# Forward pass of a network mixing attention, expert retrieval, retention and convolution

A Trainium2 kernel in Tile, and a series of changes to it. Each change is traced through the code, then its result is given.

The kernel runs four phases in turn, `block1`, `peer`, `even` and `odd`, over 256 tokens with 2048 features. `dense` streams weights in plan order: `prep` loads a raw part by DMA, splits it into high and low halves in an "hl" tile, and TensorE adds three products for each slice of a part and each token block into PSUM. Evacuations, attention units and routing are Python generators; `tick` interleaves their code, and `later` holds a unit back until every earlier spawned evacuation has ended. In `peer`, gathered rows land in buffers from the `free` list, four of which borrow "hl" slots while `self.limit` holds back the weights of `even`. Order between engines comes from dependencies recorded on tile accesses, and a tile's slot is released after its last reader.

## The inputs

The reference program's inputs, by name, type and shape:

~~~text
x: float32 [1, 256, 2048]
w_in: float32 [1, 2048, 8512]
b_gate: float32 [1, 4096]
g_norm1: float32 [1, 2048]
g_cq: float32 [1, 768]
w_uq: float32 [1, 768, 1536]
g_ckv: float32 [1, 512]
w_ukv: float32 [1, 512, 2048]
w_o_mla: float32 [1, 1024, 2048]
lambda_qk: float32 [1, 4, 64]
g_subln: float32 [1, 128]
w_o_diff: float32 [1, 1024, 2048]
w_out: float32 [1, 2048, 2048]
g_norm2: float32 [1, 2048]
w_q_peer: float32 [1, 2048, 2048]
sub_keys: float32 [1, 2, 128, 128]
expert_u: float32 [1, 16384, 2048]
expert_v: float32 [1, 16384, 2048]
g_final: float32 [2048]
ev_norm_w_2: float32 [1, 2048]
ev_w_in_2: float32 [1, 2048, 8192]
ev_conv_w_2: float32 [1, 3, 1024]
ev_w_out_2: float32 [1, 2048, 2048]
od_norm_w_2: float32 [1, 2048]
od_w_in_2: float32 [1, 2048, 4608]
od_q_norm_w_2: float32 [1, 64]
od_k_norm_w_2: float32 [1, 64]
od_sinks_2: float32 [1, 32]
od_w_out_2: float32 [1, 2048, 2048]
~~~

## The kernel

This version passes the check below. Parts that the changes do not touch are left out, as marked.

~~~python
import math
from collections import deque
from contextlib import ExitStack
import numpy as np
import concourse.bacc as bacc
import concourse.bass as bass
import concourse.tile as tile
from concourse import mybir
from concourse.bass_utils import run_bass_kernel_spmd
from concourse.masks import make_identity
F32 = mybir.dt.float32
F32R = mybir.dt.float32r
F16 = mybir.dt.float16
U32 = mybir.dt.uint32
AF = mybir.ActivationFunctionType
ALU = mybir.AluOpType
AX = mybir.AxisListType
PSUM = bass.MemoryType.PSUM
P = 128
T = 256
D = 2048
EPS = 1e-6
NEG = -1e30
LAMBDA_INIT = 0.8 - 0.6 * math.exp(-0.3 * 0)
GAINS = [("g_norm1", 16), ("g_cq", 6), ("g_ckv", 4), ("g_norm2", 16), ("g_final", 16),
         ("ev_norm", 16), ("od_norm", 16), ("g_subln", 1)]
GOFF = {}
# ... lines 28 to 31 left out
NGAIN = _o
LOOK = 3
VLAG = 36
class Builder:
    def __init__(self, tc, d, ctx):
        self.tc, self.nc, self.d, self.ctx = tc, tc.nc, d, ctx
        pool = lambda name, bufs, **kw: ctx.enter_context(tc.tile_pool(name=name, bufs=bufs, **kw))
# ... lines 39 to 51 left out
        self.now = 0
        self.seq = 0
        self.plan = []
        self.ready = {}
        self.nprep = 0
        self.ncons = 0
    def slot(self, tag, shape, dt=F32, name=None):
        return self.sl.tile(shape, dt, tag=tag, name=name or tag)
    def pair(self, tag, dt, name):
        t = self.slot(tag, [P, 32, T], dt, name=name)
        return t[:, 0:16], t[:, 16:32]
    def ev(self, shape=(P, 512), dt=F32):
        return self.evp.tile(list(shape), dt, tag="ev", name="ev")
    def at(self, shape=(P, 512), dt=F32):
        return self.atp.tile(list(shape), dt, tag="at", name="at")
    def acc(self):
        return self.accp.tile([P, 512], F32, tag="acc", name="acc")
    def tr(self):
        return self.trp.tile([P, 512], F32, tag="tr", name="tr")
    def sd(self):
        return self.sdp.tile([P, 512], F32, tag="sd", name="sd")
    def small(self, n, tag, dt=F32, bufs=None):
        return self.smp.tile([P, n], dt, tag=tag, name=tag, **({"bufs": bufs} if bufs else {}))
    def add_plan(self, w):
        nb, kc, _, kk, n = w.shape
        step = 2 if n <= 512 else 1
        for b in range(nb):
            for c in range(kc):
                for k0 in range(0, kk, step):
                    self.plan.append((w[b, c][:, k0:min(kk, k0 + step)], min(step, kk - k0), n))
    def prep(self, upto):
        nc = self.nc
        while self.nprep < min(upto, self.limit, len(self.plan)):
            src, ks, n = self.plan[self.nprep]
            raw = self.rawp.tile([P, ks, n], F32, tag="raw", name="raw")
            nc.sync.dma_start(raw, src)
            hl = self.hlp.tile([P, 2, ks, n], F32R, tag="hl", name="hl")
            hi, lo = hl[:, 0], hl[:, 1]
            nc.scalar.activation(hi, raw, AF.Copy)
            nc.vector.tensor_tensor(lo, raw, hi.bitcast(F32), op=ALU.subtract)
            self.ready[self.nprep] = [(hi[:, k], lo[:, k]) for k in range(ks)]
            self.nprep += 1
    def next_part(self):
        self.prep(self.ncons + 1 + LOOK)
        parts = self.ready.pop(self.ncons)
        self.ncons += 1
        return parts
    def spawn(self, gen, label=""):
        if gen is None:
            return
        self.seq += 1
        self.advance([gen, 0, self.seq, label, True], new=True)
    def later(self, fn, label=""):
        self.seq += 1
        self.queue.append((fn, self.seq, label))
    def advance(self, task, new=False):
        try:
            wait = next(task[0])
            task[1] = self.now + (wait or 1)
            if new:
                self.tasks.append(task)
        except StopIteration:
            if not new:
                self.tasks.remove(task)
    def tick(self, rate=0.0):
        self.now += 1
        for task in list(self.tasks):
            if task[1] <= self.now:
                self.advance(task)
        self.credit = min(self.credit + rate, 2.0)
        while self.credit >= 1.0 and self.queue:
            fn, seq, label = self.queue[0]
            if any(t[2] < seq and t[4] for t in self.tasks):
                break
            self.credit -= 1.0
            self.queue.popleft()
            self.advance([fn(), 0, seq, label, False], new=True)
    def settle(self):
        while any(t[4] for t in self.tasks):
            self.tick()
    def flush(self, label=None):
        busy = lambda: (any(label is None or t[3] == label for t in self.tasks)
                        or any(label is None or l == label for _, _, l in self.queue))
        while busy():
            self.tick(1.0)
    def dense(self, w, lhs, evac, rate=0.5):
        nc = self.nc
        nb, kc, _, kk, n = w.shape
        for b in range(nb):
            accs = [self.acc() for _ in range(2)]
            k = 0
            while k < kc * kk:
                if b == 0 and k >= (kc - 1) * kk:
                    self.settle()
                for wh, wl in self.next_part():
                    for t in range(2):
                        xh, xl = lhs(k, t)
                        o = accs[t][:, :n]
                        nc.tensor.matmul(o, xh, wh, start=(k == 0), stop=False)
                        nc.tensor.matmul(o, xh, wl, start=False, stop=False)
                        nc.tensor.matmul(o, xl, wh, start=False, stop=(k == kc * kk - 1))
                    k += 1
                self.tick(rate)
                if self.hook:
                    self.hook()
            for t in range(2):
                self.spawn(evac(b, t, accs[t][:, :n]))
    def rsqrt(self, out, ss, n, div, mul=None):
        nc = self.nc
        v = self.small(n, "rs_v")
        y = self.small(n, "rs_y")
        q = self.small(n, "rs_q")
        nc.vector.tensor_scalar(v, ss, 1.0 / div, EPS, op0=ALU.mult, op1=ALU.add)
        nc.gpsimd.tensor_tensor(y, v, self.mhalf[:, :n], op=ALU.pow)
        nc.vector.tensor_tensor(q, y, y, op=ALU.mult)
        nc.vector.tensor_tensor(q, q, v, op=ALU.mult)
        nc.vector.tensor_scalar(q, q, -0.5, 1.5, op0=ALU.mult, op1=ALU.add)
        if mul is None:
            nc.vector.tensor_tensor(out, y, q, op=ALU.mult)
        else:
            nc.vector.scalar_tensor_tensor(out, y, mul, q, op0=ALU.mult, op1=ALU.mult)
    def transpose4(self, row, n=4):
        ps = self.tr()
        for j in range(n):
            self.nc.tensor.transpose(ps[:, j * P:(j + 1) * P], row[:, j * P:(j + 1) * P], self.ident)
        return ps.rearrange("p (k t) -> p k t", t=P)[:, :n]
    def split_evac(self, ps, hi, lo, gain=None, scale=1.0, row_gain=None):
        nc = self.nc
        n = ps.shape[1]
        if gain is not None:
            u = self.at([P, n, P])
            nc.vector.tensor_tensor(u, ps, gain.unsqueeze(2).to_broadcast([P, n, P]), op=ALU.mult)
# ... lines 184 to 207 left out
    def rope_combine(self, m1, m2, half, out):
# ... lines 209 to 212 left out
        nc.vector.tensor_tensor(out[:, :, 1], a[:, :, 1], b[:, :, 0], op=ALU.add)
    def softmax_bank(self, ps, nh, W, mask, scale, sink=None):
        nc = self.nc
        s = self.at([P, nh, W])
        pv = ps.rearrange("p (h w) -> p h w", w=W)
        if isinstance(scale, float):
            nc.vector.scalar_tensor_tensor(s, pv, scale, mask.unsqueeze(1).to_broadcast([P, nh, W]),
                                           op0=ALU.mult, op1=ALU.add)
        else:
            for h in range(nh):
                nc.vector.scalar_tensor_tensor(s[:, h], pv[:, h], scale[h], mask, op0=ALU.mult, op1=ALU.add)
        nm = self.small(nh, "sm_nm")
        sm = self.small(nh, "sm_s")
        if sink is None:
            nc.vector.tensor_reduce(nm, s, axis=AX.X, op=ALU.max, negate=True)
        else:
            mx = self.small(nh, "sm_mx")
            nc.vector.tensor_reduce(mx, s, axis=AX.X, op=ALU.max)
            nc.vector.tensor_tensor(mx, mx, sink, op=ALU.max)
            nc.vector.tensor_scalar(nm, mx, -1.0, None, op0=ALU.mult)
        for h in range(nh):
            nc.scalar.activation(s[:, h], s[:, h], AF.Exp, bias=nm[:, h:h + 1], accum_out=sm[:, h:h + 1])
        if sink is not None:
            es = self.small(nh, "sm_es")
            nc.vector.tensor_tensor(es, sink, nm, op=ALU.add)
            nc.scalar.activation(es, es, AF.Exp)
            nc.vector.tensor_tensor(sm, sm, es, op=ALU.add)
        rr = self.small(nh, "sm_r")
        nc.vector.reciprocal(rr, sm)
        return s, rr
    def p_transposed(self, p, n=4):
        flat = p.rearrange("p h w -> p (h w)")
        ps = self.tr()
        for j in range(n):
            self.nc.tensor.transpose(ps[:, j * P:(j + 1) * P], flat[:, j * P:(j + 1) * P], self.ident)
        pT = self.at([P, n, P])
        self.nc.scalar.activation(pT, ps.rearrange("p (k t) -> p k t", t=P)[:, :n], AF.Copy)
        return pT
    def load(self, tile_, src):
        self.nc.gpsimd.dma_start(tile_, src)
    def cload(self, name, shape, dt=F32, pool=None):
        t = (pool or self.cst).tile(shape, dt, tag=name, name=name)
        self.load(t, self.d[name])
        return t
    def bload(self, name, n, pool=None):
        t = (pool or self.cst).tile([P, n], F32, tag=name, name=name)
        self.load(t, self.d[name].to_broadcast([P, n]))
        return t
    def build(self):
        nc, d = self.nc, self.d
        for w in ("w_ckvq", "w_kr", "w_ukv", "w_uq", "w_dqkv", "w_gate", "w_oa", "w_out1", "w_qp"):
            if w == "w_oa":
                wa, wb = d["w_oa"], d["w_ob"]
                for b in range(4):
                    for ww in (wa, wb):
                        self.add_plan(ww[b:b + 1])
            else:
                self.add_plan(d[w])
        self.limit = len(self.plan)
        for w in ("ev_in", "ev_out", "od_in", "od_out"):
            self.add_plan(d[w])
        cst = self.cst
        self.mhalf = cst.tile([P, 8], F32, tag="mhalf", name="mhalf")
        nc.gpsimd.memset(self.mhalf, -0.5)
        self.ident = cst.tile([P, P], F32, tag="ident", name="ident")
        make_identity(nc, self.ident)
        wz = cst.tile([P, 512], F16, tag="wz", name="wz")
        nc.vector.memset(wz, 0.0)
        wp = self.sd()
        for _ in range(14):
            nc.tensor.matmul(wp, wz[:, :P], wz, start=True, stop=True)
        self.block1()
        self.peer()
        self.even()
        self.odd()
    def stat_sum(self, ss4, tag):
        out = self.cst.tile([P, 2], F32, tag=tag + "_ss", name=tag + "_ss")
        self.nc.vector.tensor_reduce(out, ss4, axis=AX.X, op=ALU.add)
        return out
    def block1(self):
        nc, d, cst = self.nc, self.d, self.cst
        ph = ExitStack()
        ppool = ph.enter_context(self.tc.tile_pool(name="ph1", bufs=1))
        self.atp = ph.enter_context(self.tc.tile_pool(name="at1", bufs=8))
        gains = cst.tile([P, NGAIN], F32, tag="gains", name="gains")
        nc.sync.dma_start(gains, d["gains"])
        G = lambda n: gains[:, GOFF[n]:GOFF[n] + dict(GAINS)[n]]
# ... lines 300 to 303 left out
        for c in range(4):
            xt = xt_all[:, 4 * c:4 * c + 4]
            nc.sync.dma_start(xt, d["xT"][:, 4 * c:4 * c + 4])
            for k in range(4):
                g = G("g_norm1")[:, 4 * c + k:4 * c + k + 1]
                nc.scalar.activation(h1h[:, 4 * c + k], xt[:, k], AF.Copy, scale=g)
                nc.vector.scalar_tensor_tensor(h1l[:, 4 * c + k], xt[:, k], g, h1h[:, 4 * c + k].bitcast(F32),
                                               op0=ALU.mult, op1=ALU.subtract)
            self.prep(2 * c + 1)
        self.prep(9)
        ss1 = cst.tile([P, 2], F32, tag="ss1", name="ss1")
# ... lines 315 to 319 left out
        r1 = cst.tile([P, 2], F32, tag="r1", name="r1")
# ... lines 321 to 327 left out
        lq = ppool.tile([P, 4, 64], F32, tag="lq", name="lq")
        self.load(lq.rearrange("p a b -> p (a b)"), d["lambda_qk"].to_broadcast([P, 256]))
        lp = ppool.tile([P, 2, 64], F32, tag="lp", name="lp")
        lqv = lq.rearrange("p (a b) c -> p a b c", b=2)
        nc.vector.tensor_tensor(lp, lqv[:, :, 0], lqv[:, :, 1], op=ALU.mult)
        ls = ppool.tile([P, 2], F32, tag="ls", name="ls")
        nc.vector.tensor_reduce(ls, lp, axis=AX.X, op=ALU.add)
        nc.scalar.activation(ls, ls, AF.Exp)
        nlam = ppool.tile([P, 1], F32, tag="nlam", name="nlam")
# ... lines 337 to 341 left out
        cgain = cst.tile([P, 10], F32, tag="cgain", name="cgain")
        nc.vector.tensor_copy(cgain[:, 0:4], G("g_ckv"))
        nc.vector.tensor_copy(cgain[:, 4:10], G("g_cq"))
        ssl = cst.tile([P, 2, 3], F32, tag="ssl", name="ssl")
        rkv = cst.tile([P, 2], F32, tag="rkv", name="rkv")
        rq = cst.tile([P, 2], F32, tag="rq", name="rq")
# ... lines 348 to 375 left out
        sq = cst.tile([P, 2], F32, tag="sq", name="sq")
        nc.vector.tensor_tensor(sq, ssl[:, :, 1], ssl[:, :, 2], op=ALU.add)
        self.rsqrt(rq, sq, 2, 768)
        def to_T(row, dst, n, t):
            tp = self.transpose4(row, n)
            nc.vector.tensor_copy(dst[:, :, t * P:(t + 1) * P], tp)
# ... lines 382 to 405 left out
        def mla_unit(t, h0, nh):
            W = P * (t + 1)
            q = slice(t * P, (t + 1) * P)
            def go():
                ps = self.sd()
                for i in range(nh):
                    h = h0 + 2 * i
                    o = ps[:, i * W:(i + 1) * W]
                    hf = slice((h % 2) * 64, (h % 2) * 64 + 64)
                    nc.tensor.matmul(o, qnT[:, h, q], knT[:, h, :W], start=True, stop=False)
                    nc.tensor.matmul(o, qrT[hf, h // 2, q], krT[hf, :W], start=False, stop=True)
                p, rr = self.softmax_bank(ps, nh, W, maskA[t], 192.0 ** -0.5)
                nc.vector.tensor_tensor(p, p, rr.unsqueeze(2).to_broadcast([P, nh, W]), op=ALU.mult)
                yield 4
                pT = self.p_transposed(p)
                yield 1
                po = self.sd()
                for i in range(nh):
                    h = h0 + 2 * i
                    for k in range(t + 1):
                        nc.tensor.matmul(po[:, i * P:(i + 1) * P], vM[:, k, h * P:(h + 1) * P], pT[:, i * (t + 1) + k],
                                         start=(k == 0), stop=(k == t))
                self.split_evac(po[:, :nh * P].rearrange("p (k t) -> p k t", t=P),
                                oTh[:, h0:h0 + 2 * nh - 1:2, q], oTl[:, h0:h0 + 2 * nh - 1:2, q])
            return go
        for h0 in (0, 1):
            self.later(mla_unit(0, h0, 4), "mla")
        for h0 in (0, 1, 4, 5):
            self.later(mla_unit(1, h0, 2), "mla")
        dqk = self.slot("D", [P, 16, T], name="dqk")
        dv = ppool.tile([P, 2, 1024], F32, tag="dv", name="dv")
        def ev_dqkv(b, t, ps):
            if b < 4:
                row = self.ev()
                nc.scalar.activation(row, ps, AF.Copy, scale=r1[:, t:t + 1])
                rr = self.ev()
                self.rope(row, 8, 32, cos64[:, t], sin64[:, t],
                          rr.rearrange("p (h s d) -> p h s d", h=8, s=2))
                yield 2
                to_T(rr, dqk[:, 4 * b:4 * b + 4], 4, t)
            else:
                nc.scalar.activation(dv[:, t, (b - 4) * 512:(b - 3) * 512], ps, AF.Copy, scale=r1[:, t:t + 1])
        self.dense(d["w_dqkv"], h1, ev_dqkv, rate=0.2)
        self.flush("mla")
        dq, dk = dqk[:, 0:8], dqk[:, 8:16]
        dss = {}
        dpo = {}
        def diff_unit(t, h0, nh, first, last):
            W = P * (t + 1)
            q = slice(t * P, (t + 1) * P)
            def go():
                pss = [self.sd(), self.sd()]
                for i in range(nh):
                    for m in range(2):
                        hf = slice(m * 64, m * 64 + 64)
                        nc.tensor.matmul(pss[m][:, i * W:(i + 1) * W], dq[hf, h0 + i, q], dk[hf, h0 + i, :W],
                                         start=True, stop=True)
                es, rs = zip(*[self.softmax_bank(pss[m], nh, W, maskA[t], 64.0 ** -0.5) for m in range(2)])
                nc.vector.tensor_scalar(rs[1], rs[1], nlam, None, op0=ALU.mult)
                pp = es[0]
                nc.vector.tensor_tensor(pp, pp, rs[0].unsqueeze(2).to_broadcast([P, nh, W]), op=ALU.mult)
                for i in range(nh):
                    nc.vector.scalar_tensor_tensor(pp[:, i], es[1][:, i], rs[1][:, i:i + 1], pp[:, i],
                                                   op0=ALU.mult, op1=ALU.add)
                yield 4
                pT = self.p_transposed(pp, nh * (t + 1))
                yield 1
                if first:
                    dpo[t] = self.ev()
                    dss[t] = self.small(4, "dss")
                po = self.sd()
                ro, ss = dpo[t], dss[t]
                for i in range(nh):
                    h = h0 + i
                    for k in range(t + 1):
                        nc.tensor.matmul(po[:, i * P:(i + 1) * P], pT[:, i * (t + 1) + k], dv[:, k, h * P:(h + 1) * P],
                                         start=(k == 0), stop=(k == t))
                j = self.at()
                for i in range(nh):
                    c = (h0 + i) % 4
                    nc.scalar.activation(j[:, :P], po[:, i * P:(i + 1) * P], AF.Square, accum_out=ss[:, c:c + 1])
                c0 = h0 % 4
                nc.vector.tensor_copy(ro[:, c0 * P:(c0 + nh) * P], po[:, :nh * P])
                if last:
                    rd = self.small(4, "rd")
                    self.rsqrt(rd, ss, 4, 128, mul=1.0 - LAMBDA_INIT)
                    rov = ro.rearrange("p (h d) -> p h d", d=P)
                    nc.vector.tensor_tensor(rov, rov, rd.unsqueeze(2).to_broadcast([P, 4, P]), op=ALU.mult)
                    yield 2
                    self.row_to_lhs(ro, oTh, oTl, 8 + h0 // 4 * 4, t, 4, scale=G("g_subln"))
# ... lines 496 to 503 left out
        def ev_gate(b, t, ps):
            if t == 0:
                bg = ppool.tile([P, 512], F32, tag="bg", name="bg")
# ... lines 507 to 520 left out
            def ev_a(_, t, ps, sl=sl):
                nc.vector.scalar_tensor_tensor(ga[:, t, sl], ga[:, t, sl], 1.0, ps, op0=ALU.add, op1=ALU.mult)
# ... lines 523 to 530 left out
        ss2 = cst.tile([P, 2, 4], F32, tag="ss2", name="ss2")
# ... lines 532 to 542 left out
        self.r2 = cst.tile([P, 2], F32, tag="r2", name="r2")
        self.rsqrt(self.r2, s2, 2, D)
        ph.close()
    def peer(self):
        nc, d, cst = self.nc, self.d, self.cst
        ph = ExitStack()
        pp = ph.enter_context(self.tc.tile_pool(name="ph2", bufs=1))
        self.atp = ph.enter_context(self.tc.tile_pool(name="at2", bufs=3))
# ... lines 551 to 553 left out
        io = pp.tile([P, 16], F32, tag="io", name="io")
        nc.gpsimd.iota(io, [[1, 16]], base=0, channel_multiplier=0, allow_small_or_imprecise_dtypes=True)
        eidx = pp.tile([P, 2, P], U32, tag="eidx", name="eidx")
        eidv = pp.tile([P, 2, P], U32, tag="eidv", name="eidv")
        gate = pp.tile([P, 2, P], F32, tag="gate", name="gate")
        dots = pp.tile([P, 2, P], F32, tag="dots", name="dots")
        ef = pp.tile([P, 2, P], F32, tag="ef", name="ef")
# ... lines 561 to 580 left out
        def rt(n, tag, dt=F32):
            return pp.tile([P, n], dt, tag=tag, name=tag, bufs=2)
# ... lines 583 to 588 left out
        def route(b, t, sc):
            sl = slice(32 * b, 32 * b + 32)
            V = rt(64, "rt_v").rearrange("p (h w s) -> p h w s", h=2, w=2)
            I = rt(64, "rt_i", U32).rearrange("p (h w s) -> p h w s", h=2, w=2)
            for j in range(4):
                tmp = self.at([P, P])
                top16(sc[:, j * P:(j + 1) * P], V[:, j // 2, j % 2], I[:, j // 2, j % 2], tmp)
                yield 1
            tab = rt(64, "rt_tab").rearrange("p (h w s) -> p h w s", h=2, w=2)
            nc.vector.tensor_copy(tab, I)
            nc.vector.tensor_scalar(tab[:, :, 0], tab[:, :, 0], float(P), None, op0=ALU.mult)
            cand = self.at([P, 2, 16, 16])
            nc.vector.tensor_tensor(cand, V[:, :, 0].unsqueeze(3).to_broadcast([P, 2, 16, 16]),
                                    V[:, :, 1].unsqueeze(2).to_broadcast([P, 2, 16, 16]), op=ALU.add)
            cs = rt(32, "rt_cs")
            ci = rt(32, "rt_ci", U32)
            for i in range(2):
                tmp = self.at([P, 256])
                s = slice(i * 16, (i + 1) * 16)
                top16(cand[:, i].rearrange("p a b -> p (a b)"), cs[:, s], ci[:, s], tmp)
                yield 1
            ab = rt(64, "rt_ab", U32).rearrange("p (k w) -> p k w", w=2)
            nc.vector.tensor_single_scalar(ab[:, :, 0], ci, 4, op=ALU.logical_shift_right)
            nc.vector.tensor_single_scalar(ab[:, :, 1], ci, 15, op=ALU.bitwise_and)
            f = rt(64, "rt_f").rearrange("p (k w) -> p k w", w=2)
            nc.vector.tensor_copy(f, ab)
            q = eq.rearrange("p (k w a) -> p k w a", w=2, a=16)
            nc.vector.tensor_tensor(q.rearrange("p k w a -> p (k w) a"),
                                    f.rearrange("p k w -> p (k w)").unsqueeze(2).to_broadcast([P, 64, 16]),
                                    io.unsqueeze(1).to_broadcast([P, 64, 16]), op=ALU.is_equal)
            yield 1
            q4 = eq.rearrange("p (h s a) -> p h s a", h=2, s=16)
            nc.vector.tensor_tensor(q4, q4, tab.rearrange("p h w s -> p h (w s)").unsqueeze(2).to_broadcast([P, 2, 16, 32]),
                                    op=ALU.mult)
            nc.vector.tensor_reduce(ef[:, t, sl], eq.rearrange("p (k a) -> p k a", a=32), axis=AX.X, op=ALU.add)
            nc.vector.tensor_copy(eidx[:, t, sl], ef[:, t, sl])
            yield 1
            gv = gate[:, t, sl].rearrange("p (h s) -> p h s", s=16)
            c = cs.rearrange("p (h s) -> p h s", s=16)
            nc.vector.tensor_tensor(gv, c, c[:, :, 0:1].to_broadcast([P, 2, 16]), op=ALU.subtract)
            nc.scalar.activation(gate[:, t, sl], gate[:, t, sl], AF.Exp)
            spread(eidv[:, t, sl], ef[:, t], b, nc.vector.tensor_copy)
            s2 = self.small(2, "s2")
            nc.vector.tensor_reduce(s2, gv, axis=AX.X, op=ALU.add)
            nc.vector.reciprocal(s2, s2)
            nc.vector.tensor_tensor(gv, gv, s2.unsqueeze(2).to_broadcast([P, 2, 16]), op=ALU.mult)
            ready[t] = 32 * b + 32
# ... lines 636 to 650 left out
        ss3 = cst.tile([P, 2, 4], F32, tag="ss3", name="ss3")
        fgain = cst.tile([P, 16], F32, tag="fgain", name="fgain")
# ... lines 653 to 669 left out
        def vpos(v):
            t, b, r = v // P, v // 32 % 4, v % 32
            return t, b, r // 4, r % 4
# ... lines 673 to 689 left out
        def give(g):
            if st["keep"] or not g[1]:
                free.append(g)
            else:
                st["gone"] += 1
        def weights(t, b):
# ... lines 696 to 701 left out
            lw = pp.tile([P, 4, 8, 32], F32, tag="lw", name="lw", bufs=2)
# ... lines 703 to 713 left out
        def use_v(v):
# ... lines 715 to 728 left out
            if v % P == P - 1:
                t = v // P
                if t == 0:
                    self.h3.append(self.slot("B", [P, 2, 2, 16, P], F32R, name="h3"))
                for n in range(4):
                    c = slice(n * 512, (n + 1) * 512)
                    nc.vector.tensor_tensor(xres[:, t, c], st["acc"][n], xres[:, t, c], op=ALU.add)
                    self.spawn(after_v(n, t))
        def step():
            fill()
            while st["use"] < len(seq):
                kind, j = seq[st["use"]]
                if (kind, j) not in held or (kind == "v" and vpos(j)[:2] not in lws):
                    return
                (use_u if kind == "u" else use_v)(j)
                st["use"] += 1
                fill()
                if kind == "v" or j < VLAG:
                    return
        n = [0]
        def hook():
            n[0] += 1
            if n[0] % 2 == 0:
                step()
        self.hook = hook
        self.dense(d["w_qp"], self.h2, ev_qp, rate=0.0)
        self.hook = None
        for _ in range(4):
            free.append((self.hlp.tile([P, D], F32, tag="hl", name="hg"), True))
        late = [0, 1, 2, 3]
        with self.tc.manual_schedule(engines={mybir.EngineType.PE, mybir.EngineType.Pool}):
            while st["use"] < len(seq):
                if st["use"] >= VLAG + 4 and ready[0] == P and not any(x[3] == "late" for x in self.tasks):
                    if late:
                        b = late.pop(0)
                        self.spawn(route(b, 1, sc1[:, b]), "late")
                    elif ready[1] == P and sc1 is not None:
                        free.append((gslot[:, 3], False))
                        sc1 = None
                self.tick()
                step()
                if st["keep"] and st["use"] >= len(seq) - 16:
                    st["keep"] = False
                    for g in [g for g in free if g[1]]:
                        free.remove(g)
                        st["gone"] += 1
                if st["gone"] == 4:
                    st["gone"] = 0
                    self.limit = len(self.plan)
                    self.prep(self.ncons + 1 + LOOK)
        self.flush()
        s3 = self.stat_sum(ss3, "r3")
        self.r3 = cst.tile([P, 2], F32, tag="r3", name="r3")
        self.rsqrt(self.r3, s3, 2, D)
        ph.close()
    def even(self):
        nc, d, cst = self.nc, self.d, self.cst
        ph = ExitStack()
        pp = ph.enter_context(self.tc.tile_pool(name="ph3", bufs=1))
        self.atp = ph.enter_context(self.tc.tile_pool(name="at3", bufs=5))
        xres = self.xres
        h3t = self.h3[0]
        gfj = self.slot("A", [P, 3, D], name="gfj")
        gf, junk = gfj[:, 0], gfj[:, 1:3]
        self.load(gf, d["g_final"].to_broadcast([P, D]))
        ssy = cst.tile([P, 2], F32, tag="ssy", name="ssy")
# ... lines 795 to 797 left out
        ry = cst.tile([P, 2], F32, tag="ry", name="ry")
        rr = cst.tile([P, 2], F32, tag="rr", name="rr")
        rh = cst.tile([P, 2], F32, tag="rh", name="rh")
        self.rsqrt(ry, ssy, 2, D)
        nc.vector.tensor_tensor(rr, ry, self.r3, op=ALU.mult)
        nc.vector.tensor_scalar(rh, rr, 0.5, None, op0=ALU.mult)
        cos = self.cload("cos256", [P, 2, P], pool=pp)
        sin = self.cload("sin256", [P, 2, P], pool=pp)
# ... lines 806 to 813 left out
        kd = pp.tile([P, 1024], F32, tag="kd", name="kd")
        zT = pp.tile([P, 4, T + 2], F32, tag="zT", name="zT")
# ... lines 816 to 825 left out
            def go():
                ps = self.sd()
                for i in range(2):
                    for dh in range(2):
                        k = (2 * pr + i) * 2 + dh
                        nc.tensor.matmul(ps[:, i * P:(i + 1) * P], kT[:, k, q], qT[:, k, q],
                                         start=(dh == 0), stop=(dh == 1))
                sT = self.at([P, 2, P])
                nc.vector.tensor_tensor(sT, ps[:, :2 * P].rearrange("p (h i) -> p h i", i=P),
                                        decT[:, 2 * pr:2 * pr + 2], op=ALU.mult)
                prevs = []
                yield 1
                if t == 1:
                    qd = self.at([P, 2, 2, P])
                    nc.vector.tensor_tensor(qd, qT[:, 4 * pr:4 * pr + 4, q].rearrange("p (h a) t -> p h a t", a=2),
                                            qdec[:, 2 * pr:2 * pr + 2].unsqueeze(2).to_broadcast([P, 2, 2, P]), op=ALU.mult)
                    for i in range(2):
                        h = 2 * pr + i
                        pk = self.sd()
                        for dh in range(2):
                            c = h * 256 + dh * P
                            nc.tensor.matmul(pk[:, dh * 256:(dh + 1) * 256], kd[:, c:c + P], vr[:, 0, h * 256:(h + 1) * 256],
                                             start=True, stop=True)
                        pv = self.at([P, 2, 256])
                        nc.scalar.activation(pv, pk.rearrange("p (a e) -> p a e", a=2), AF.Copy)
                        prevs.append(pv)
                    yield 1
                po = self.sd()
                for i in range(2):
                    h = 2 * pr + i
                    o = po[:, i * 256:(i + 1) * 256]
                    nc.tensor.matmul(o, sT[:, i], vr[:, t, h * 256:(h + 1) * 256], start=True, stop=(t == 0))
                    if t == 1:
                        for dh in range(2):
                            nc.tensor.matmul(o, qd[:, i, dh], prevs[i][:, dh], start=False, stop=(dh == 1))
                ss = self.small(2, "ret_ss")
                j = self.at()
                for i in range(2):
                    nc.scalar.activation(j[:, :256], po[:, i * 256:(i + 1) * 256], AF.Square, accum_out=ss[:, i:i + 1])
                rt = self.small(2, "ret_r")
                self.rsqrt(rt, ss, 2, 256, mul=0.5)
                row = self.ev()
                for i in range(2):
                    c = slice((2 * pr + i) * 256, (2 * pr + i + 1) * 256)
                    nc.vector.scalar_tensor_tensor(row[:, i * 256:(i + 1) * 256], po[:, i * 256:(i + 1) * 256], rt[:, i:i + 1],
                                                   sg[:, t, c], op0=ALU.mult, op1=ALU.mult)
                yield 4
                self.row_to_lhs(row, eTh, eTl, 4 * pr, t, 4)
            return go
        def ev_in(b, t, ps):
# ... lines 876 to 899 left out
            else:
# ... lines 901 to 905 left out
                elif kind == 1:
                    u = hold.pop(("u", t))
                    nc.vector.scalar_tensor_tensor(u, ps, r, u, op0=ALU.mult, op1=ALU.mult)
                    yield 2
                    tp = self.transpose4(u)
                    nc.vector.tensor_copy(zT[:, :, 2 + t * P:2 + (t + 1) * P], tp)
                    c = pp.tile([P, 4, P], F32, tag="cv", name="cv", bufs=2)
                    for k in range(4):
                        w = lambda i: cw[:, 4 * half + k, i:i + 1]
                        z = lambda i: zT[:, k, t * P + i:t * P + i + P]
                        nc.vector.tensor_scalar(c[:, k], z(0), w(0), None, op0=ALU.mult)
                        nc.vector.scalar_tensor_tensor(c[:, k], z(1), w(1), c[:, k], op0=ALU.mult, op1=ALU.add)
                        nc.vector.scalar_tensor_tensor(c[:, k], z(2), w(2), c[:, k], op0=ALU.mult, op1=ALU.add)
                    hold["c", t] = c
                elif kind == 2:
                    g = self.ev()
                    nc.scalar.activation(g, ps, AF.Copy, scale=r)
                    hold["g", t] = g
                else:
                    th = silu2(ps, t)
                    g = hold.pop(("g", t))
                    nc.vector.tensor_tensor(th, th, g, op=ALU.mult)
                    nc.vector.scalar_tensor_tensor(g, ps, r, th, op0=ALU.mult, op1=ALU.mult)
                    yield 2
                    tp = self.transpose4(g)
                    c = hold.pop(("c", t))
                    nc.vector.scalar_tensor_tensor(c, tp, 0.5, c, op0=ALU.mult, op1=ALU.mult)
                    k0 = 8 + 4 * half
                    nc.scalar.activation(eTh[:, k0:k0 + 4, s], c, AF.Copy)
                    nc.vector.tensor_tensor(eTl[:, k0:k0 + 4, s], c, eTh[:, k0:k0 + 4, s].bitcast(F32), op=ALU.subtract)
        h3 = lambda k, t: (h3t[:, t, 0, k], h3t[:, t, 1, k])
        self.dense(d["ev_in"], h3, ev_in, rate=0.1)
        self.flush()
        h4h, h4l = self.pair("B", F32R, "h4")
        ss4 = cst.tile([P, 2, 4], F32, tag="ss4", name="ss4")
        def ev_out(b, t, ps):
            sl = slice(b * 512, (b + 1) * 512)
            nc.vector.tensor_tensor(xres[:, t, sl], ps, xres[:, t, sl], op=ALU.add)
            j = self.ev()
            nc.scalar.activation(j, xres[:, t, sl], AF.Square, accum_out=ss4[:, t, b:b + 1])
            yield 2
            self.row_to_lhs(xres[:, t, sl], h4h, h4l, 4 * b, t, 4, self.G("od_norm"))
        eT = lambda k, t: (eTh[:, k, t * P:(t + 1) * P], eTl[:, k, t * P:(t + 1) * P])
        self.dense(d["ev_out"], eT, ev_out)
        self.h4 = lambda k, t: (h4h[:, k, t * P:(t + 1) * P], h4l[:, k, t * P:(t + 1) * P])
        s4 = self.stat_sum(ss4, "r4")
        self.r4 = cst.tile([P, 2], F32, tag="r4", name="r4")
        self.rsqrt(self.r4, s4, 2, D)
        ph.close()
    def odd(self):
        nc, d, cst = self.nc, self.d, self.cst
        ph = ExitStack()
        pp = ph.enter_context(self.tc.tile_pool(name="ph4", bufs=1))
        self.atp = ph.enter_context(self.tc.tile_pool(name="at4", bufs=9))
        xres, r4 = self.xres, self.r4
        rh = cst.tile([P, 2], F32, tag="rh4", name="rh4")
        nc.vector.tensor_scalar(rh, r4, 0.5, None, op0=ALU.mult)
        sinks = self.bload("sinks", 32, pool=pp)
        tabs = {}
        for n in ("q", "k"):
            w = self.bload(n + "_norm", 64, pool=pp)
            tb = pp.tile([P, 2, 2, 2, 32], F32, tag=n + "tab", name=n + "tab")
# ... lines 968 to 972 left out
        qo = self.slot("G", [P, 32, T], name="qo")
        qT = qo[:, 0:16]
        orow = qo[:, 16:32].rearrange("p (t b) c -> p t (b c)", t=2)
        kT = pp.tile([P, 4, T], F32, tag="kTo", name="kTo")
        vo = pp.tile([P, 2, 256], F32, tag="vo", name="vo")
        masks = self.masks
        maskO = {0: masks[:, 1], 1: masks[:, 2:4].rearrange("p a b -> p (a b)")}
        qrs = pp.tile([P, 2, 32], F32, tag="qrs", name="qrs")
        def norm_rope(row, H, tab, t, out, rs=None):
# ... lines 982 to 986 left out
            nc.vector.tensor_reduce(ss[:, :H], j, axis=AX.X, op=ALU.add)
            if rs is None:
                rk = self.small(8, "o_rs")
                self.rsqrt(rk[:, :H], ss[:, :H], H, 64)
                nc.vector.tensor_tensor(rv, rv, rk[:, :H].unsqueeze(2).to_broadcast([P, H, 64]), op=ALU.mult)
            m1, m2 = self.at([P, w]), self.at([P, w])
            for m, i in ((m1, 0), (m2, 1)):
                nc.vector.tensor_tensor(m.rearrange("p (h d) -> p h d", d=64), rv,
                                        tab[:, t, i].rearrange("p s d -> p (s d)").unsqueeze(1).to_broadcast([P, H, 64]), op=ALU.mult)
            self.rope_combine(m1, m2, 32, out)
            if rs is not None:
                self.rsqrt(rs, ss[:, :H], H, 64, mul=64.0 ** -0.5)
        def att_unit(g, t, h0, nh):
            W = P * (t + 1)
            q = slice(t * P, (t + 1) * P)
            head = lambda i, m: h0 + 2 * i + m
            def go():
                pss = [self.sd(), self.sd()]
                with self.tc.manual_schedule(engines={mybir.EngineType.PE}):
                    for i in range(nh):
                        for m in range(2):
                            hf = slice(m * 64, m * 64 + 64)
                            nc.tensor.matmul(pss[m][:, i * W:(i + 1) * W], qT[hf, head(i, m) // 2, q], kT[hf, g, :W],
                                             start=True, stop=True)
                prs = [self.softmax_bank(pss[m], nh, W, maskO[t],
                                         [qrs[:, t, head(i, m):head(i, m) + 1] for i in range(nh)],
                                         sinks[:, h0 + m:h0 + m + 2 * nh - 1:2]) for m in range(2)]
                yield 4
                po = None
                for m in range(2):
                    p, rr = prs[m]
                    pT = self.p_transposed(p)
                    yield 1
                    if po is None:
                        po = self.sd()
                    for i in range(nh):
                        o = po[:, (2 * i + m) * 64:(2 * i + m + 1) * 64]
                        for k in range(t + 1):
                            nc.tensor.matmul(o, pT[:, i * (t + 1) + k], vo[:, k, g * 64:(g + 1) * 64],
                                             start=(k == 0), stop=(k == t))
                for m in range(2):
                    for i in range(nh):
                        h = head(i, m)
                        nc.scalar.activation(orow[:, t, h * 64:(h + 1) * 64], po[:, (2 * i + m) * 64:(2 * i + m + 1) * 64],
                                             AF.Copy, scale=prs[m][1][:, i:i + 1])
            return go
        def ev_in(b, t, ps):
            r = r4[:, t:t + 1]
            s = slice(t * P, (t + 1) * P)
            if b == 0:
                row = self.ev()
                nc.scalar.activation(row[:, :256], ps[:, :256], AF.Copy, scale=r)
                nc.scalar.activation(vo[:, t], ps[:, 256:], AF.Copy, scale=r)
                ro = self.ev()
                rv = ro.rearrange("p (h u d) -> p h u d", h=4, u=2)
                norm_rope(row, 4, tabs["k"], t, rv[:, :, 0].rearrange("p h (s d) -> p h s d", s=2))
                nc.vector.tensor_copy(rv[:, :, 1], rv[:, :, 0])
                yield 6 + t
                tp = self.transpose4(ro)
                nc.vector.tensor_copy(kT[:, :, s], tp)
            elif b < 5:
                row = self.ev()
                nc.scalar.activation(row, ps, AF.Copy, scale=r)
                ro = self.ev()
                g = b - 1
                norm_rope(row, 8, tabs["q"], t, ro.rearrange("p (h s d) -> p h s d", h=8, s=2), qrs[:, t, 8 * g:8 * g + 8])
                nh = 4 if t == 0 else 2
                for h0 in range(8 * g, 8 * g + 8, 2 * nh):
                    self.later(att_unit(g, t, h0, nh), f"o{g}")
                yield 4 + t
                tp = self.transpose4(ro)
                nc.vector.tensor_copy(qT[:, 4 * g:4 * g + 4, s], tp)
            else:
                if t == 0:
                    self.flush(f"o{b - 5}")
                c = slice((b - 5) * 512, (b - 4) * 512)
                th = self.ev()
                nc.scalar.activation(th, ps, AF.Tanh, scale=rh[:, t:t + 1])
                w = self.ev()
                nc.vector.scalar_tensor_tensor(w, ps, r, orow[:, t, c], op0=ALU.mult, op1=ALU.mult)
                nc.vector.scalar_tensor_tensor(w, th, 1.0, w, op0=ALU.add, op1=ALU.mult)
                yield 2
                self.row_to_lhs(w, oh, ol, 4 * (b - 5), t, 4, scale=0.5)
        oh, ol = self.pair("A", F32R, "oo")
        self.dense(d["od_in"], self.h4, ev_in, rate=0.5)
        self.flush()
        def ev_out(b, t, ps):
            sl = slice(b * 512, (b + 1) * 512)
            o = self.ev()
            nc.vector.tensor_tensor(o, ps, xres[:, t, sl], op=ALU.add)
            nc.sync.dma_start(d["out_0_dram"][t * P:(t + 1) * P, sl], o)
        oT = lambda k, t: (oh[:, k, t * P:(t + 1) * P], ol[:, k, t * P:(t + 1) * P])
        self.dense(d["od_out"], oT, ev_out)
        ph.close()
def pack(w, n=512, kk=4):
    k, m = w.shape
    kc = k // (P * kk)
    return np.ascontiguousarray(w.reshape(kc, kk, P, m // n, n).transpose(3, 0, 2, 1, 4))
def chan(a):
    return np.ascontiguousarray(a.reshape(-1, P).T)
# ... lines 1087 to 1158 left out
def build(ins):
    nc = bacc.Bacc("TRN2", target_bir_lowering=False, num_devices=1)
    d = {n: nc.dram_tensor(n, v.shape, mybir.dt.from_np(v.dtype), kind="ExternalInput").ap() for n, v in ins.items()}
    d["out_0_dram"] = nc.dram_tensor("out_0_dram", [T, D], F32, kind="ExternalOutput").ap()
# ... lines 1163 to 1171 left out
~~~

## The check

Each version is built for the chip and then run in the instruction-level simulator with its race detector on. The run must end, and the outputs must be finite and agree with the reference within bounds. A version can fail by a data race (a PSUM bank conflict among them), a semaphore race, a deadlock, NaN or inf, wrong values, a read of memory that it has not written, or a refusal by the build. The simulator fills memory that was never written with NaN and refuses most reads of bytes that still belong to an earlier tile. Tile gives a tile its slot at its first write; tiles of one tag take their slots in the order in which the code first writes them, while other ready work may be reordered; a deadlock over slots is found when the kernel is built.

## Change 1, to the kernel above

~~~diff
--- before.py
+++ after.py
@@ -81,7 +81,7 @@
                     self.plan.append((w[b, c][:, k0:min(kk, k0 + step)], min(step, kk - k0), n))
     def prep(self, upto):
         nc = self.nc
-        while self.nprep < min(upto, self.limit, len(self.plan)):
+        while self.nprep < min(upto, len(self.plan)):
             src, ks, n = self.plan[self.nprep]
             raw = self.rawp.tile([P, ks, n], F32, tag="raw", name="raw")
             nc.sync.dma_start(raw, src)
@@ -268,7 +268,6 @@
                         self.add_plan(ww[b:b + 1])
             else:
                 self.add_plan(d[w])
-        self.limit = len(self.plan)
         for w in ("ev_in", "ev_out", "od_in", "od_out"):
             self.add_plan(d[w])
         cst = self.cst
@@ -756,26 +755,24 @@
         for _ in range(4):
             free.append((self.hlp.tile([P, D], F32, tag="hl", name="hg"), True))
         late = [0, 1, 2, 3]
-        with self.tc.manual_schedule(engines={mybir.EngineType.PE, mybir.EngineType.Pool}):
-            while st["use"] < len(seq):
-                if st["use"] >= VLAG + 4 and ready[0] == P and not any(x[3] == "late" for x in self.tasks):
-                    if late:
-                        b = late.pop(0)
-                        self.spawn(route(b, 1, sc1[:, b]), "late")
-                    elif ready[1] == P and sc1 is not None:
-                        free.append((gslot[:, 3], False))
-                        sc1 = None
-                self.tick()
-                step()
-                if st["keep"] and st["use"] >= len(seq) - 16:
-                    st["keep"] = False
-                    for g in [g for g in free if g[1]]:
-                        free.remove(g)
-                        st["gone"] += 1
-                if st["gone"] == 4:
-                    st["gone"] = 0
-                    self.limit = len(self.plan)
-                    self.prep(self.ncons + 1 + LOOK)
+        while st["use"] < len(seq):
+            if st["use"] >= 20 and ready[0] == P and not any(x[3] == "late" for x in self.tasks):
+                if late:
+                    b = late.pop(0)
+                    self.spawn(route(b, 1, sc1[:, b]), "late")
+                elif ready[1] == P and sc1 is not None:
+                    free.append((gslot[:, 3], False))
+                    sc1 = None
+            self.tick()
+            step()
+            if st["keep"] and st["use"] >= len(seq) - 16:
+                st["keep"] = False
+                for g in [g for g in free if g[1]]:
+                    free.remove(g)
+                    st["gone"] += 1
+            if st["gone"] == 4:
+                st["gone"] = 0
+                self.prep(self.ncons + 1 + LOOK)
         self.flush()
         s3 = self.stat_sum(ss3, "r3")
         self.r3 = cst.tile([P, 2], F32, tag="r3", name="r3")
@@ -999,36 +996,26 @@
         def att_unit(g, t, h0, nh):
             W = P * (t + 1)
             q = slice(t * P, (t + 1) * P)
-            head = lambda i, m: h0 + 2 * i + m
             def go():
-                pss = [self.sd(), self.sd()]
-                with self.tc.manual_schedule(engines={mybir.EngineType.PE}):
-                    for i in range(nh):
-                        for m in range(2):
-                            hf = slice(m * 64, m * 64 + 64)
-                            nc.tensor.matmul(pss[m][:, i * W:(i + 1) * W], qT[hf, head(i, m) // 2, q], kT[hf, g, :W],
-                                             start=True, stop=True)
-                prs = [self.softmax_bank(pss[m], nh, W, maskO[t],
-                                         [qrs[:, t, head(i, m):head(i, m) + 1] for i in range(nh)],
-                                         sinks[:, h0 + m:h0 + m + 2 * nh - 1:2]) for m in range(2)]
+                ps = self.sd()
+                for i in range(nh):
+                    h = h0 + 2 * i
+                    hf = slice((h % 2) * 64, (h % 2) * 64 + 64)
+                    nc.tensor.matmul(ps[:, i * W:(i + 1) * W], qT[hf, h // 2, q], kT[hf, g, :W], start=True, stop=True)
+                p, rr = self.softmax_bank(ps, nh, W, maskO[t], [qrs[:, t, h0 + 2 * i:h0 + 2 * i + 1] for i in range(nh)],
+                                          sinks[:, h0:h0 + 2 * nh - 1:2])
                 yield 4
-                po = None
-                for m in range(2):
-                    p, rr = prs[m]
-                    pT = self.p_transposed(p)
-                    yield 1
-                    if po is None:
-                        po = self.sd()
-                    for i in range(nh):
-                        o = po[:, (2 * i + m) * 64:(2 * i + m + 1) * 64]
-                        for k in range(t + 1):
-                            nc.tensor.matmul(o, pT[:, i * (t + 1) + k], vo[:, k, g * 64:(g + 1) * 64],
-                                             start=(k == 0), stop=(k == t))
-                for m in range(2):
-                    for i in range(nh):
-                        h = head(i, m)
-                        nc.scalar.activation(orow[:, t, h * 64:(h + 1) * 64], po[:, (2 * i + m) * 64:(2 * i + m + 1) * 64],
-                                             AF.Copy, scale=prs[m][1][:, i:i + 1])
+                pT = self.p_transposed(p)
+                yield 2
+                po = self.sd()
+                for i in range(nh):
+                    for k in range(t + 1):
+                        nc.tensor.matmul(po[:, i * 64:(i + 1) * 64], pT[:, i * (t + 1) + k], vo[:, k, g * 64:(g + 1) * 64],
+                                         start=(k == 0), stop=(k == t))
+                for i in range(nh):
+                    h = h0 + 2 * i
+                    nc.scalar.activation(orow[:, t, h * 64:(h + 1) * 64], po[:, i * 64:(i + 1) * 64], AF.Copy,
+                                         scale=rr[:, i:i + 1])
             return go
         def ev_in(b, t, ps):
             r = r4[:, t:t + 1]
@@ -1053,6 +1040,7 @@
                 nh = 4 if t == 0 else 2
                 for h0 in range(8 * g, 8 * g + 8, 2 * nh):
                     self.later(att_unit(g, t, h0, nh), f"o{g}")
+                    self.later(att_unit(g, t, h0 + 1, nh), f"o{g}")
                 yield 4 + t
                 tp = self.transpose4(ro)
                 nc.vector.tensor_copy(qT[:, 4 * g:4 * g + 4, s], tp)
~~~

The change removes `self.limit` from `prep`, takes the gather loop out of `manual_schedule` with late routing from `st["use"] >= 20`, and splits `att_unit` into one unit per head parity. Two things are to be checked: whether the four `hg` tiles can get "hl" slots without waiting on weights consumed only in `even`, and whether the units queued under each label write every head's columns of `orow`.

`w_qp` is the last weight planned before `ev_in`; call the plan length there L. `next_part` calls `self.prep(self.ncons + 1 + LOOK)`, so at `ncons` = L - 1 it now prepares up to L + 3. Parts L, L + 1 and L + 2 of `ev_in` take three "hl" slots ahead of the `hg` tiles. The pool's line is left out; four slots are what the four `hg` tiles need and `LOOK + 1` parts fill. With four, the slot of the last `w_qp` part goes to the first `hg`, and the second `hg` finds none.

Its gather waits for a release. The three weight tiles are released by the first matmuls of `self.dense(d["ev_in"], ...)`, which read `h3t`. That tile is taken in `use_v` at `v % P == P - 1`, after the gathered rows are summed. The first `hg` circulates through `free` while `st["keep"]` holds, so its last reader stands near the end of `seq`, behind rows due in the second. All four holders wait on the waiter.

In `att_unit`, `h0` and `h0 + 1` with `h = h0 + 2 * i` cover heads 8g to 8g + 7 for both t, so `orow` is complete. The build still finds the slot circle.

Verdict: it deadlocks.

Result: the version deadlocked.

~~~text
DeadlockException: Deadlock detected!
Tile gfj_9383 (needed by I-9384, InstDMACopy from kernel.py::252) is waiting for a slot of tag 'A' of pool 'sl' (bufs=1); all of that tag's slots are held by hj_5123.
Tile hg_6020 (needed by I-6038, InstDMACopy from kernel.py::685) is waiting for a slot of tag 'hl' of pool 'hlp' (bufs=4); all of that tag's slots are held by hg_6019, hl_5933, hl_5967, hl_5990.
Tile raw_9486 (needed by I-9487, InstDMACopy from kernel.py::87) is waiting for a slot of tag 'raw' (without tag= or offset=, a tile's tag is its name) of pool 'rawp' (bufs=4); all of that tag's slots are held by raw_9241, raw_9435, raw_9452, raw_9469.
If the tiles on a line above must be live at the same time, raise bufs= for their tag or give some of them another tag.
  line 1156, in kernel: nc = build(ins)
[cut]
~~~

## Change 2, to the kernel above

~~~diff
--- before.py
+++ after.py
@@ -134,22 +134,31 @@
                         or any(label is None or l == label for _, _, l in self.queue))
         while busy():
             self.tick(1.0)
-    def dense(self, w, lhs, evac, rate=0.5):
+    def products(self, o, xh, xl, wh, wl, start, stop):
+        nc = self.nc
+        nc.tensor.matmul(o, xh, wh, start=start, stop=False)
+        nc.tensor.matmul(o, xh, wl, start=False, stop=False)
+        nc.tensor.matmul(o, xl, wh, start=False, stop=stop)
+    def dense(self, w, lhs, evac, rate=0.5, lead=0):
         nc = self.nc
         nb, kc, _, kk, n = w.shape
         for b in range(nb):
             accs = [self.acc() for _ in range(2)]
             k = 0
+            if b == 0 and lead:
+                ws = [x for j in range(lead) for x in self.ready.pop(self.ncons + j)]
+                for t in range(2):
+                    for i, (wh, wl) in enumerate(ws):
+                        self.products(accs[t][:, :n], *lhs(i, t), wh, wl, i == 0, False)
+                self.ncons += lead
+                k = len(ws)
+                self.tick(rate)
             while k < kc * kk:
                 if b == 0 and k >= (kc - 1) * kk:
                     self.settle()
                 for wh, wl in self.next_part():
                     for t in range(2):
-                        xh, xl = lhs(k, t)
-                        o = accs[t][:, :n]
-                        nc.tensor.matmul(o, xh, wh, start=(k == 0), stop=False)
-                        nc.tensor.matmul(o, xh, wl, start=False, stop=False)
-                        nc.tensor.matmul(o, xl, wh, start=False, stop=(k == kc * kk - 1))
+                        self.products(accs[t][:, :n], *lhs(k, t), wh, wl, k == 0, k == kc * kk - 1)
                     k += 1
                 self.tick(rate)
                 if self.hook:
@@ -276,6 +285,8 @@
         nc.gpsimd.memset(self.mhalf, -0.5)
         self.ident = cst.tile([P, P], F32, tag="ident", name="ident")
         make_identity(nc, self.ident)
+        first = cst.tile([P, 1], F32, tag="first", name="first")
+        nc.scalar.activation(first, self.mhalf[:, :1], AF.Copy)
         wz = cst.tile([P, 512], F16, tag="wz", name="wz")
         nc.vector.memset(wz, 0.0)
         wp = self.sd()
@@ -455,11 +466,12 @@
             q = slice(t * P, (t + 1) * P)
             def go():
                 pss = [self.sd(), self.sd()]
-                for i in range(nh):
-                    for m in range(2):
-                        hf = slice(m * 64, m * 64 + 64)
-                        nc.tensor.matmul(pss[m][:, i * W:(i + 1) * W], dq[hf, h0 + i, q], dk[hf, h0 + i, :W],
-                                         start=True, stop=True)
+                with self.tc.manual_schedule(engines={mybir.EngineType.PE}):
+                    for i in range(nh):
+                        for m in range(2):
+                            hf = slice(m * 64, m * 64 + 64)
+                            nc.tensor.matmul(pss[m][:, i * W:(i + 1) * W], dq[hf, h0 + i, q], dk[hf, h0 + i, :W],
+                                             start=True, stop=True)
                 es, rs = zip(*[self.softmax_bank(pss[m], nh, W, maskA[t], 64.0 ** -0.5) for m in range(2)])
                 nc.vector.tensor_scalar(rs[1], rs[1], nlam, None, op0=ALU.mult)
                 pp = es[0]
@@ -934,7 +946,7 @@
                     nc.scalar.activation(eTh[:, k0:k0 + 4, s], c, AF.Copy)
                     nc.vector.tensor_tensor(eTl[:, k0:k0 + 4, s], c, eTh[:, k0:k0 + 4, s].bitcast(F32), op=ALU.subtract)
         h3 = lambda k, t: (h3t[:, t, 0, k], h3t[:, t, 1, k])
-        self.dense(d["ev_in"], h3, ev_in, rate=0.1)
+        self.dense(d["ev_in"], h3, ev_in, rate=0.1, lead=LOOK + 1)
         self.flush()
         h4h, h4l = self.pair("B", F32R, "h4")
         ss4 = cst.tile([P, 2, 4], F32, tag="ss4", name="ss4")
@@ -999,36 +1011,26 @@
         def att_unit(g, t, h0, nh):
             W = P * (t + 1)
             q = slice(t * P, (t + 1) * P)
-            head = lambda i, m: h0 + 2 * i + m
             def go():
-                pss = [self.sd(), self.sd()]
-                with self.tc.manual_schedule(engines={mybir.EngineType.PE}):
-                    for i in range(nh):
-                        for m in range(2):
-                            hf = slice(m * 64, m * 64 + 64)
-                            nc.tensor.matmul(pss[m][:, i * W:(i + 1) * W], qT[hf, head(i, m) // 2, q], kT[hf, g, :W],
-                                             start=True, stop=True)
-                prs = [self.softmax_bank(pss[m], nh, W, maskO[t],
-                                         [qrs[:, t, head(i, m):head(i, m) + 1] for i in range(nh)],
-                                         sinks[:, h0 + m:h0 + m + 2 * nh - 1:2]) for m in range(2)]
+                ps = self.sd()
+                for i in range(nh):
+                    h = h0 + 2 * i
+                    hf = slice((h % 2) * 64, (h % 2) * 64 + 64)
+                    nc.tensor.matmul(ps[:, i * W:(i + 1) * W], qT[hf, h // 2, q], kT[hf, g, :W], start=True, stop=True)
+                p, rr = self.softmax_bank(ps, nh, W, maskO[t], [qrs[:, t, h0 + 2 * i:h0 + 2 * i + 1] for i in range(nh)],
+                                          sinks[:, h0:h0 + 2 * nh - 1:2])
                 yield 4
-                po = None
-                for m in range(2):
-                    p, rr = prs[m]
-                    pT = self.p_transposed(p)
-                    yield 1
-                    if po is None:
-                        po = self.sd()
-                    for i in range(nh):
-                        o = po[:, (2 * i + m) * 64:(2 * i + m + 1) * 64]
-                        for k in range(t + 1):
-                            nc.tensor.matmul(o, pT[:, i * (t + 1) + k], vo[:, k, g * 64:(g + 1) * 64],
-                                             start=(k == 0), stop=(k == t))
-                for m in range(2):
-                    for i in range(nh):
-                        h = head(i, m)
-                        nc.scalar.activation(orow[:, t, h * 64:(h + 1) * 64], po[:, (2 * i + m) * 64:(2 * i + m + 1) * 64],
-                                             AF.Copy, scale=prs[m][1][:, i:i + 1])
+                pT = self.p_transposed(p)
+                yield 2
+                po = self.sd()
+                for i in range(nh):
+                    for k in range(t + 1):
+                        nc.tensor.matmul(po[:, i * 64:(i + 1) * 64], pT[:, i * (t + 1) + k], vo[:, k, g * 64:(g + 1) * 64],
+                                         start=(k == 0), stop=(k == t))
+                for i in range(nh):
+                    h = h0 + 2 * i
+                    nc.scalar.activation(orow[:, t, h * 64:(h + 1) * 64], po[:, i * 64:(i + 1) * 64], AF.Copy,
+                                         scale=rr[:, i:i + 1])
             return go
         def ev_in(b, t, ps):
             r = r4[:, t:t + 1]
~~~

The change adds `products` and a `lead` path in `dense` for `ev_in`, an early activation into `first`, a PE `manual_schedule` in `diff_unit`, and an `att_unit` covering every second head from `h0`. Two things are to be checked: whether `self.ready` holds all `LOOK + 1` parts when `dense` pops them, and whether the queued units write every column of `orow` that `ev_in` reads.

When `st["gone"] == 4`, `peer` raises `self.limit` and calls `self.prep(self.ncons + 1 + LOOK)`, which with `LOOK = 3` leaves `nprep` at `ncons + 4`. The `w_qp` call of `dense` has returned by then, so `ncons` stays put until `ev_in`. The lead path pops `self.ncons + j` for j = 0 to 3, which are the four parts stored. It then advances `ncons` by 4 and sets `k = len(ws)`. That place holds.

`go` ends by writing `orow[:, t, h * 64:(h + 1) * 64]` with `h = h0 + 2 * i`. For t = 0, `nh` is 4 and the loop gives `h0` = 8g, hence heads 8g, 8g + 2, 8g + 4 and 8g + 6. For t = 1, `nh` is 2 and `h0` is 8g or 8g + 4, hence the same four heads. One unit is queued for each `h0`.

Gate block b = 5 at t = 0 multiplies `ps` by `orow[:, t, c]`, columns 0 to 511. Columns 64 to 127 belong to head 1, which no queued unit computes. The read covers bytes of `qo` that were not written, and a chip would feed stale data into the output.

Verdict: it reads memory that it has not written, or goes out of bounds.

Result: the version read memory that it had not written, or went out of bounds.

~~~text
RuntimeError: Attempt to read data for sbuf tensor qo_12777 (id: 1418) accessed memory that's potentially conflicting with
  - qkv_9439 (line 59, 
~~~

## Change 3, to the kernel above

~~~diff
--- before.py
+++ after.py
@@ -999,36 +999,26 @@
         def att_unit(g, t, h0, nh):
             W = P * (t + 1)
             q = slice(t * P, (t + 1) * P)
-            head = lambda i, m: h0 + 2 * i + m
             def go():
-                pss = [self.sd(), self.sd()]
-                with self.tc.manual_schedule(engines={mybir.EngineType.PE}):
-                    for i in range(nh):
-                        for m in range(2):
-                            hf = slice(m * 64, m * 64 + 64)
-                            nc.tensor.matmul(pss[m][:, i * W:(i + 1) * W], qT[hf, head(i, m) // 2, q], kT[hf, g, :W],
-                                             start=True, stop=True)
-                prs = [self.softmax_bank(pss[m], nh, W, maskO[t],
-                                         [qrs[:, t, head(i, m):head(i, m) + 1] for i in range(nh)],
-                                         sinks[:, h0 + m:h0 + m + 2 * nh - 1:2]) for m in range(2)]
+                ps = self.sd()
+                for i in range(nh):
+                    h = h0 + 2 * i
+                    hf = slice((h % 2) * 64, (h % 2) * 64 + 64)
+                    nc.tensor.matmul(ps[:, i * W:(i + 1) * W], qT[hf, h // 2, q], kT[hf, g, :W], start=True, stop=True)
+                p, rr = self.softmax_bank(ps, nh, W, maskO[t], [qrs[:, t, h0 + 2 * i:h0 + 2 * i + 1] for i in range(nh)],
+                                          sinks[:, h0:h0 + 2 * nh - 1:2])
                 yield 4
-                po = None
-                for m in range(2):
-                    p, rr = prs[m]
-                    pT = self.p_transposed(p)
-                    yield 1
-                    if po is None:
-                        po = self.sd()
-                    for i in range(nh):
-                        o = po[:, (2 * i + m) * 64:(2 * i + m + 1) * 64]
-                        for k in range(t + 1):
-                            nc.tensor.matmul(o, pT[:, i * (t + 1) + k], vo[:, k, g * 64:(g + 1) * 64],
-                                             start=(k == 0), stop=(k == t))
-                for m in range(2):
-                    for i in range(nh):
-                        h = head(i, m)
-                        nc.scalar.activation(orow[:, t, h * 64:(h + 1) * 64], po[:, (2 * i + m) * 64:(2 * i + m + 1) * 64],
-                                             AF.Copy, scale=prs[m][1][:, i:i + 1])
+                pT = self.p_transposed(p)
+                yield 2
+                po = self.sd()
+                for i in range(nh):
+                    for k in range(t + 1):
+                        nc.tensor.matmul(po[:, i * 64:(i + 1) * 64], pT[:, i * (t + 1) + k], vo[:, k, g * 64:(g + 1) * 64],
+                                         start=(k == 0), stop=(k == t))
+                for i in range(nh):
+                    h = h0 + 2 * i
+                    nc.scalar.activation(orow[:, t, h * 64:(h + 1) * 64], po[:, i * 64:(i + 1) * 64], AF.Copy,
+                                         scale=rr[:, i:i + 1])
             return go
         def ev_in(b, t, ps):
             r = r4[:, t:t + 1]
@@ -1053,6 +1043,7 @@
                 nh = 4 if t == 0 else 2
                 for h0 in range(8 * g, 8 * g + 8, 2 * nh):
                     self.later(att_unit(g, t, h0, nh), f"o{g}")
+                    self.later(att_unit(g, t, h0 + 1, nh), f"o{g}")
                 yield 4 + t
                 tp = self.transpose4(ro)
                 nc.vector.tensor_copy(qT[:, 4 * g:4 * g + 4, s], tp)
~~~

The change makes `att_unit` handle one head parity with one score bank, drops its PE `manual_schedule`, and queues a second unit at `h0 + 1`. Two things are to be checked: whether the two units together write every head's columns of `orow` before the gate blocks read them, and whether the `sd` and `at` tiles that interleaved units hold can always be released for the next unit.

`go` writes `orow[:, t, h * 64:(h + 1) * 64]` for `h = h0 + 2 * i`. At t = 0, `nh` is 4 and `h0` is 8g: one unit writes the four even heads of the group and the unit at `h0 + 1` the four odd ones. At t = 1, `nh` is 2 and `h0` is 8g or 8g + 4, so four units write two heads each. Together they fill the 512 columns that gate block b = g + 5 reads, and `self.flush(f"o{b - 5}")` runs until no task or queue entry carries the label.

Each `sd` tile is taken, filled and last read between two yields: `ps` by the reads in `softmax_bank`, `po` by the closing activations. A suspended unit therefore holds none. Of `at` it holds one tile, `p` until the transposes read it and `pT` after that. A unit lives six ticks (`yield 4`, `yield 2`). Credit is capped at 2.0 and gains at most 1.0 a tick, so six ticks start at most 2 + 5 = 7 units, against nine slots in "at4". `norm_rope`, called without a yield, keeps no `at` tile across ticks. Each unit also keeps one `sm_r` tile, where a unit before the change kept two over the same six ticks. The slots keep being released.

Verdict: it passes the check.

Result: the version passed the check.

## Change 4, on top of change 3

~~~diff
--- before.py
+++ after.py
@@ -756,26 +756,25 @@
         for _ in range(4):
             free.append((self.hlp.tile([P, D], F32, tag="hl", name="hg"), True))
         late = [0, 1, 2, 3]
-        with self.tc.manual_schedule(engines={mybir.EngineType.PE, mybir.EngineType.Pool}):
-            while st["use"] < len(seq):
-                if st["use"] >= VLAG + 4 and ready[0] == P and not any(x[3] == "late" for x in self.tasks):
-                    if late:
-                        b = late.pop(0)
-                        self.spawn(route(b, 1, sc1[:, b]), "late")
-                    elif ready[1] == P and sc1 is not None:
-                        free.append((gslot[:, 3], False))
-                        sc1 = None
-                self.tick()
-                step()
-                if st["keep"] and st["use"] >= len(seq) - 16:
-                    st["keep"] = False
-                    for g in [g for g in free if g[1]]:
-                        free.remove(g)
-                        st["gone"] += 1
-                if st["gone"] == 4:
-                    st["gone"] = 0
-                    self.limit = len(self.plan)
-                    self.prep(self.ncons + 1 + LOOK)
+        while st["use"] < len(seq):
+            if st["use"] >= 20 and ready[0] == P and not any(x[3] == "late" for x in self.tasks):
+                if late:
+                    b = late.pop(0)
+                    self.spawn(route(b, 1, sc1[:, b]), "late")
+                elif ready[1] == P and sc1 is not None:
+                    free.append((gslot[:, 3], False))
+                    sc1 = None
+            self.tick()
+            step()
+            if st["keep"] and st["use"] >= len(seq) - 16:
+                st["keep"] = False
+                for g in [g for g in free if g[1]]:
+                    free.remove(g)
+                    st["gone"] += 1
+            if st["gone"] == 4:
+                st["gone"] = 0
+                self.limit = len(self.plan)
+                self.prep(self.ncons + 1 + LOOK)
         self.flush()
         s3 = self.stat_sum(ss3, "r3")
         self.r3 = cst.tile([P, 2], F32, tag="r3", name="r3")
~~~

The change takes the gather loop in `peer` out of `manual_schedule` for PE and Pool and starts late routing at `st["use"] >= 20` instead of `VLAG + 4`. Two things are to be checked: whether gathers reusing the `free` buffers, `gslot[:, 3]` included, stay ordered after those buffers' last readers, and whether late `route` calls finish `eidx`, `eidv` and `gate` for token block 1 before their use.

`free` receives four `hg` tiles, each [P, D], and later `gslot[:, 3]`. The `hg` tiles and the tile behind `gslot` are tracked, so a gather into one is recorded as a write after every reader coded earlier, whichever engine that reader runs on. That dependency does not come from `manual_schedule`. `gslot[:, 3]` is appended only under `elif ready[1] == P and sc1 is not None`. `ready[1]` becomes 128 in the last printed statement of `route` with b = 3, and no "late" task is live at that branch, so all of `route`'s reads of `sc1` are coded before that append. `self.limit` still stops `prep` at the end of `w_qp`, which leaves the "hl" slots to the four `hg` tiles, and tiles of one tag are still first written in code order.

`route` as printed has eight yields of one tick, and `not any(x[3] == "late" ...)` admits one late task at a time, so four routes take 32 passes. Each writes its 32 columns of `eidx`, `eidv` and `gate` before `ready[t] = 32 * b + 32`. The threshold moves from 36 + 4 = 40 uses to 20, with `ready[0] == P` kept. The writes therefore come no later against an unaltered `seq`; a use coded behind them stays behind, and read-after-write tracking holds it there.

Verdict: it passes the check.

Result: the version passed the check.

## Change 5, on top of change 4

~~~diff
--- before.py
+++ after.py
@@ -81,7 +81,7 @@
                     self.plan.append((w[b, c][:, k0:min(kk, k0 + step)], min(step, kk - k0), n))
     def prep(self, upto):
         nc = self.nc
-        while self.nprep < min(upto, self.limit, len(self.plan)):
+        while self.nprep < min(upto, len(self.plan)):
             src, ks, n = self.plan[self.nprep]
             raw = self.rawp.tile([P, ks, n], F32, tag="raw", name="raw")
             nc.sync.dma_start(raw, src)
~~~

The change drops `self.limit` from the bound in `prep`, so weight preparation is limited only by `upto` and the plan's length. Two things are to be checked: whether the four `hg` tiles can get their "hl" slots while every earlier "hl" tile still has a reachable last reader, and whether the parts in `self.ready` when `even` starts are those its first `next_part` calls pop.

`next_part` asks for `self.prep(self.ncons + 1 + LOOK)`. With L the plan length after `w_qp`, at its last part, index L - 1, this is L + 3, and nothing in `prep` now stops at L. Three `ev_in` parts are split into "hl" tiles before the gathers write any `hg`. The pool's line is left out; four slots are what the four `hg` tiles need and `LOOK + 1` parts fill. With four, three hold those weights, and the first `hg` takes the one that part L - 1 gives up. The second `hg` needs a fifth.

The weights' readers are the opening matmuls of `self.dense(d["ev_in"], ...)`. Those read `h3t`, a tile that `use_v` takes at `v % P == P - 1`, once gathered rows have been summed into `st["acc"]`. The first `hg` goes back to `free` while `st["keep"]` holds, so its last reader lies near the end of `seq`, behind rows that the second must receive. The gather waits for a slot, the slots wait for their readers, and the readers wait for the gather.

The entries are in order: L, L + 1 and L + 2 are in `self.ready`, the later `prep` call adds L + 3, and `ready.pop(self.ncons)` would start at L. The build never gets past the slots.

Verdict: it deadlocks.

Result: the version deadlocked.

~~~text
DeadlockException: Deadlock detected!
Tile gfj_9383 (needed by I-9384, InstDMACopy from kernel.py::252) is waiting for a slot of tag 'A' of pool 'sl' (bufs=1); all of that tag's slots are held by hj_5123.
Tile hg_6020 (needed by I-6038, InstDMACopy from kernel.py::686) is waiting for a slot of tag 'hl' of pool 'hlp' (bufs=4); all of that tag's slots are held by hg_6019, hl_5933, hl_5967, hl_5990.
Tile raw_9486 (needed by I-9487, InstDMACopy from kernel.py::87) is waiting for a slot of tag 'raw' (without tag= or offset=, a tile's tag is its name) of pool 'rawp' (bufs=4); all of that tag's slots are held by raw_9241, raw_9435, raw_9452, raw_9469.
If the tiles on a line above must be live at the same time, raise bufs= for their tag or give some of them another tag.
  line 1158, in kernel: nc = build(ins)
[cut]
~~~
